# A change to a kernel

A Trainium2 kernel in Tile. Each change is traced through the code before it is run; then its result is given, and at the end why.

## The inputs

From the reference program:

~~~python
D_MODEL = 1024
BATCH = 1
SEQ = 512
DEPTH = 1
D_RNN = 1344
RNN_BLOCKS = 16
RNN_BLOCK_W = D_RNN // RNN_BLOCKS
RNN_CONV_W = 4
LRU_C = 8.0
N_HEADS = 16
N_KV = 4
HEAD_DIM = 64
GROUP = N_HEADS // N_KV
CMP_LEN = 32
CMP_STRIDE = 16
CMP_HIDDEN = 128
SEL_LEN = 64
N_SELECT = 16
WINDOW = 512
Q_BLOCK = 64
D_FF = 3 * D_MODEL
FFN_CONV_W = 3
EPS = 1e-6
NEG = -1e30
FORCE = 1e6
kernel_name = 'hybrid_rglru_nsa_convffn'
_drawn_inputs = setup_inputs
def setup_inputs(seed: int = 0) -> dict:
    key = jax.random.key(seed)
    k = jax.random.split(key, 28)
    def nrm(kk, shape, scale):
        return jax.random.normal(kk, shape, jnp.float32) * scale
    d, hd = D_MODEL, HEAD_DIM
    n_in = 2 * D_RNN + N_HEADS * hd + 6 * N_KV * hd + 3 * N_HEADS + 2 * d
    u = jax.random.uniform(k[9], (D_RNN,), jnp.float32, 0.9, 0.999)
    sg = u ** (1.0 / LRU_C)
    lam = jnp.log(sg) - jnp.log1p(-sg)
    return {
        'x': nrm(k[0], (BATCH, SEQ, d), 1.0),
        'norm1_g': 1.0 + nrm(k[1], (d,), 0.02),
        'w_in': nrm(k[2], (d, n_in), d ** -0.5),
        'rnn_conv_w': nrm(k[3], (RNN_CONV_W, D_RNN), RNN_CONV_W ** -0.5),
        'rnn_conv_b': nrm(k[4], (D_RNN,), 0.02),
        'rg_w_a': nrm(k[5], (RNN_BLOCKS, RNN_BLOCK_W, RNN_BLOCK_W), RNN_BLOCK_W ** -0.5),
        'rg_b_a': nrm(k[6], (D_RNN,), 0.02),
        'rg_w_x': nrm(k[7], (RNN_BLOCKS, RNN_BLOCK_W, RNN_BLOCK_W), RNN_BLOCK_W ** -0.5),
        'rg_b_x': nrm(k[8], (D_RNN,), 0.02),
        'lru_lambda': lam,
        'w_rnn_out': nrm(k[10], (D_RNN, d), D_RNN ** -0.5),
        'q_norm_g': 1.0 + nrm(k[11], (hd,), 0.02),
        'k_cmp_norm_g': 1.0 + nrm(k[12], (hd,), 0.02),
        'k_slc_norm_g': 1.0 + nrm(k[13], (hd,), 0.02),
        'k_win_norm_g': 1.0 + nrm(k[14], (hd,), 0.02),
        'cmp_pe_k': nrm(k[15], (CMP_LEN, hd), 0.1),
        'cmp_w1_k': nrm(k[16], (CMP_LEN * hd, CMP_HIDDEN), (CMP_LEN * hd) ** -0.5),
        'cmp_w2_k': nrm(k[17], (CMP_HIDDEN, hd), CMP_HIDDEN ** -0.5),
        'cmp_pe_v': nrm(k[18], (CMP_LEN, hd), 0.1),
        'cmp_w1_v': nrm(k[19], (CMP_LEN * hd, CMP_HIDDEN), (CMP_LEN * hd) ** -0.5),
        'cmp_w2_v': nrm(k[20], (CMP_HIDDEN, hd), CMP_HIDDEN ** -0.5),
        'w_attn_out': nrm(k[21], (N_HEADS * hd, d), (N_HEADS * hd) ** -0.5),
        'w_out': nrm(k[22], (d, d), d ** -0.5),
        'norm2_g': 1.0 + nrm(k[23], (d,), 0.02),
        'w_up': nrm(k[24], (d, 2 * D_FF), d ** -0.5),
        'ffn_conv_w': nrm(k[25], (FFN_CONV_W, 2 * D_FF), FFN_CONV_W ** -0.5),
        'ffn_conv_b': nrm(k[26], (2 * D_FF,), 0.02),
        'w_down': nrm(k[27], (D_FF, d), D_FF ** -0.5),
    }
def setup_inputs(seed=0):
    import zlib
    import numpy as np
    out = dict(_drawn_inputs(seed))
    spreads = {}
    factors = {'norm1_g': 6.662,
     'rg_b_a': 24.75,
     'rg_b_x': 8.0,
     'q_norm_g': 8.0,
     'k_cmp_norm_g': 50.155,
     'k_slc_norm_g': 8.0,
     'k_win_norm_g': 8.0,
     'cmp_pe_k': 8.0,
     'cmp_pe_v': 27.536,
     'norm2_g': 15.532,
     'ffn_conv_b': 15.375,
     'rnn_conv_b': 3.635}
    for name, (base, spread) in spreads.items():
        noise = np.random.default_rng([zlib.crc32(name.encode()), seed]).standard_normal(out[name].shape)
        drawn = base * np.exp(spread * noise) if base else spread * noise
        out[name] = jnp.asarray(drawn.astype(out[name].dtype))
    for name, factor in factors.items():
        out[name] = (out[name] * factor).astype(out[name].dtype)
    return out
~~~

## The kernel

This version passes the check below. Parts that the changes do not touch are left out, as marked.

~~~python
from contextlib import ExitStack, nullcontext
import numpy as np
import concourse.bass as bass
import concourse.tile as tile
from concourse import mybir
F32 = mybir.dt.float32
F32R = mybir.dt.float32r
I32 = mybir.dt.int32
AF = mybir.ActivationFunctionType
ALU = mybir.AluOpType
AX = mybir.AxisListType
PSUM = bass.MemoryType.PSUM
S = 512
D = 1024
D_RNN = 1344
D_FF = 3072
CH = 126
NCH = 11
NEG = -8e30
EPS = 1e-6
KO = D // 128
FC = D_FF // 128
# ... lines 23 to 26 left out
C_ID, C_ONE, C_MASK, C_CM, C_C01, C_BO, C_RM, C_HL = 0, 128, 256, 768, 896, 1024, 1026, 1030
NC_ = 1032
FILLS = [("q", 2), ("q", 3), ("qn", 1), ("k", 1), ("mga", 0), ("mga", 1), ("q", 4), ("q", 5), ("kf", 2), ("qn", 2),
         ("v", 1), ("mga", 2), ("q", 6), ("mga", 3), ("q", 7), ("qn", 3)]
# ... lines 31 to 42 stand in the diff
NPL = 6
DLAST = 2
SUM_AT, SUM_RATE = 20, ((43, 1.0), (66, 2.4), (82, 16.0), (116, 2.0), (999, 3.0))
WLEAD = 2
EARLY = "mmSSSmmSSmmm"
RNN_STEPS = ("rx0 rx1 rx2 rx3 rg0 rx4 rx5 rg1 scan0 rgate0 rgate1 rg2 rgate2 rgate3 rx6 gelu0 rx7 rgate4 rgate5 rg3 "
             "scan1 rx8 rx9 rgate6 rx10 rgate7 gelu1 rgate8 rg4 rg5 scan2 rgate9 gelu2")
# ... lines 50 to 55 stand in the diff
    p += [("w1v", 0, 1024), ("w1v", 1, 1024), ("q", 1, 1024), ("w2", 0, 192)]
    p += [("v0", 0, 912), ("v0", 1, 912), ("v0", 2, 608)]
    for k, c in FILLS:
        if k == "k":
            p += [("ks", c, 1024), ("kw", c, 1024)]
        elif k == "v":
            p += [("v1", 0, 1024), ("v1", 1, 1024)]
        elif k in ("q", "mga", "mgr"):
            p.append((k, c, 1024))
    p += [("ao", c, 1024) for c in range(8)]
# ... lines 66 to 77 stand in the diff
WIDX = {(n, c): i for i, (n, c, _) in enumerate(PLAN)}
def drain(g):
    while True:
        try:
# ... lines 82 to 86 left out
class Kern:
    def __init__(self, tc, nc, a, out):
        self.tc, self.nc, self.a, self.out = tc, nc, a, out
        self.wpos = 0
        self.wpri = 0
        self.pool_lo = False
# ... lines 93 to 99 stand in the diff
        raw = (rp or self.wp).tile([128, 1024], F32, name="wraw", bufs=1 if one else 2)
        hi = self.wp.tile([128, 1024], F32R, name="whi", bufs=3)
        lo = self.wp.tile([128, 1024], F32R, name="wlo", bufs=3)
        return raw, hi, lo
    def _wprep(self, i, rp=None, pri=None):
        nc = self.nc
        name, c, n = PLAN[i]
        more = self.rp2 if rp is None and i % 2 else None
        if name == "w2":
            raw = self.ea.tile([128, n], F32, name="w2r")
            hi, lo = (self.wp.tile([128, 1024], F32R, name=t, bufs=3) for t in ("whi", "wlo"))
        else:
# ... lines 112 to 118 stand in the diff
                 "u2": ((0, 512, s(0)), (512, 1024, s(1))),
                 "u3": ((0, 512, s(2)), (512, 1024, w[:, 512:1024]))}[name]
        else:
            q = ((0, n, w),)
        for o, e, src in q:
            dma = nc.sync.dma_start(raw[:, o:e], src)
        while self.sum_at <= i:
# ... lines 126 to 128 left out
        with self.tc.high_priority(self.wpri if pri is None else pri):
            self.last_hi = nc.scalar.copy(hi[:, :n], raw[:, :n])
            if self.pool_lo:
                for o in range(0, n, 256):
                    e = slice(o, min(o + 256, n))
                    nc.gpsimd.tensor_sub(lo[:, e], raw[:, e], hi[:, e].bitcast(F32))
            else:
                e = 512 if name == "rob" else n
                nc.vector.tensor_sub(lo[:, :e], raw[:, :e], hi[:, :e].bitcast(F32))
        if name == "rob":
            r = rows(NCH - 1)
            b = lambda x: x[:r, 512:].rearrange("p (m b c) -> p m b c", m=2, b=2)[:, :, 1]
            with self.tc.high_priority(HPRI):
                nc.vector.tensor_sub(b(hi), b(raw), b(hi).bitcast(F32))
        if name == "rg" and n == 1024:
            x = hi[:, 512:]
            with self.tc.high_priority(HPRI):
                nc.scalar.activation(x, x.bitcast(F32), AF.Copy, scale=self.cc[:, C_HL:C_HL + 1])
                nc.vector.scalar_tensor_tensor(x, lo[:, 512:].bitcast(F32), self.cc[:, C_HL + 1:C_HL + 2],
                                               x.bitcast(F32), ALU.mult, ALU.add)
        self.wready[(name, c)] = (hi, lo)
    def w(self, name, c, ahead=1):
        i = WIDX[(name, c)]
        while self.wpos <= min(i + ahead, len(PLAN) - 1):
            self._wprep(self.wpos)
            self.wpos += 1
        return self.wready.pop((name, c))
    def mm3(self, ps, wt, cols, rhs, first, last, rows=128):
        nc = self.nc
        wh, wl = (w[:rows, cols] for w in wt)
        xh, xl = (x[:rows] for x in rhs)
        nc.tensor.matmul(ps, wh, xh, start=first, stop=False)
        nc.tensor.matmul(ps, wh, xl, start=False, stop=False)
        nc.tensor.matmul(ps, wl, xh, start=False, stop=last)
    def proj_g(self, name, c):
        wt = self.w(name, c)
        ps = self.mmps()
        for k in range(KO):
            self.mm3(ps, wt, slice(128 * k, 128 * k + 128), (self.xh[:, k], self.xl[:, k]), k == 0, k == KO - 1)
            yield
        return ps
    def mmps(self):
        if self.early is None:
            return self.ps.tile([128, S], F32, name="mm", bufs=self.mmb)
        tag = EARLY[self.early]
        self.early += 1
        return self.ps.tile([128, S], F32, name="em", tag={"m": "mm", "S": "S"}[tag], bufs={"m": 2, "S": 3}[tag])
    def proj(self, name, c):
        return drain(self.proj_g(name, c))
    def split(self, hi, lo, src):
        self.nc.scalar.copy(hi, src)
        self.nc.vector.tensor_sub(lo, src, hi.bitcast(F32))
    def rsqrt(self, y, m, t):
        v = self.nc.vector
        v.tensor_scalar(y.bitcast(I32), m.bitcast(I32), -0.5, 1597463007.0, op0=ALU.mult, op1=ALU.add)
        v.tensor_mul(t, y, y)
        v.tensor_mul(t, t, m)
        v.scalar_tensor_tensor(t, t, -10.0 / 3, t, ALU.add, ALU.mult)
        v.scalar_tensor_tensor(y, t, 5.0, y, ALU.add, ALU.mult)
        v.tensor_mul(t, y, y)
        v.scalar_tensor_tensor(t, t, -0.5 * (3.0 / 8) ** 3, m, ALU.mult, ALU.mult)
        v.scalar_tensor_tensor(y, t, 1.5 * 3.0 / 8, y, ALU.add, ALU.mult)
    def norm_in(self, k, x, gcol):
        nc = self.nc
        g = self.pp[:, gcol + k:gcol + k + 1]
        nc.scalar.activation(self.xh[:, k], x, AF.Copy, scale=g)
        return nc.vector.scalar_tensor_tensor(self.xl[:, k], x, g, self.xh[:, k].bitcast(F32), ALU.mult, ALU.subtract)
    def norm_sq(self, k, x, pool):
# ... lines 197 to 200 left out
        else:
            sq = pool.tile([128, S], F32, name="sq", bufs=2)
            nc.scalar.activation(sq, x, AF.Square)
            nc.gpsimd.tensor_tensor(self.sqa, self.sqa, sq, ALU.add)
    def build(self):
        tc, nc, a = self.tc, self.nc, self.a
        tp = lambda name, **kw: tc.tile_pool(name=name, bufs=1, reuse_waits="tile", **kw)
        L = ExitStack()
        with L:
# ... lines 210 to 212 left out
            xp = self.xp = L.enter_context(tp("xp"))
            drp = self.drp = L.enter_context(tc.tile_pool(name="drp", bufs=1, space=bass.MemoryType.DRAM))
            self.mg = {}
            for n in ("mga", "mgr"):
                for c in range(8):
                    self.mg[n, c] = drp.tile([128, S], F32, name=f"{n}{c}")
# ... lines 219 to 225 left out
            self.xh = xp.tile([128, KO, S], F32R, name="xh")
            self.xl = xp.tile([128, KO, S], F32R, name="xl")
            R2 = ExitStack()
            with R2:
                with tp("at") as self.at, ExitStack() as at_ps, tc.manual_schedule(engines={mybir.EngineType.PE}):
                    self.ps = at_ps.enter_context(tp("psA", space=PSUM))
                    self.mmb = 2
# ... lines 233 to 239 left out
                    self.ot = otp.tile([128, KO, S], F32, name="ot")
# ... lines 241 to 250 left out
                self.ma = mgp.tile([128, KO, S], F32, name="ma")
                PB = ExitStack()
                self.ps = PB.enter_context(tp("psB", space=PSUM))
                self.mmb = 7
                with tp("xr") as self.xr:
                    self.attn_out()
            with tp("hgp", side="right") as self.hgp:
                self.hgh, self.hgl = {}, {}
                self.wpri = HPRI
                with tp("rnn") as self.rn:
# ... lines 261 to 268 stand in the diff
            with tp("ff") as self.ff, tc.manual_schedule(engines={mybir.EngineType.PE}):
                self.ffn()
            PB.close()
    def run(self, g):
        while True:
# ... lines 274 to 278 left out
    def norm1(self):
        nc, a, at = self.nc, self.a, self.ea
        self.queue = []
        self.gather = False
        self.ms_l = MS_L0
        x = at.tile([128, KO, S], F32, name="x")
# ... lines 285 to 287 left out
        wt = [self.wtiles(), self.wtiles()]
        n = 256
        c = [slice(n * j, n * j + n) for j in range(4)]
        for j in range(4):
            for i in range(2):
                nc.sync.dma_start(wt[i][0][:, c[j]], a["w"][i, :, c[j]])
# ... lines 294 to 298 left out
        for j in range(4):
            for i in range(2):
                k = 2 * j + i
                raw, hi, lo = wt[i]
                self.split(hi[:, c[j]], lo[:, c[j]], raw[:, c[j]])
                xl = self.norm_in(k, x[:, k], P_G1)
                if i == 1:
                    for kk in (k - 1, k):
                        for ps, w in zip(pss, wt):
                            self.mm3(ps, w[1:], slice(128 * kk, 128 * kk + 128), (self.xh[:, kk], self.xl[:, kk]),
                                     kk == 0, kk == KO - 1)
                if k == KO - 1:
# ... lines 311 to 314 left out
        for k in range(KO):
# ... lines 316 to 321 left out
            if k:
                with self.tc.issue_after(xl.ins):
                    nc.vector.tensor_tensor(sqa, sqa, sq, ALU.add)
        self.rstd2t = self.cst.tile([128, 4], F32, name="rstd2t")
        e = at.tile([128, 4, 128], F32, name="rse")
        def token_rstd():
            ms = msp[:, 0:8].rearrange("p (t c) -> p t c", t=4)
            for t in range(4):
                nc.tensor.matmul(ms[:, t], sqa[:, 128 * t:128 * t + 128], self.cc[:, C_ONE:C_ONE + 2],
# ... lines 331 to 333 left out
            with self.tc.high_priority(HPRI):
                nc.vector.tensor_scalar(m, ms[:, :, 0], 1.0 / D, EPS, op0=ALU.mult, op1=ALU.add)
                self.rsqrt(self.rstdt, m, w)
                nc.scalar.copy(e, self.rstdt.rearrange("p (t o) -> p t o", o=1).to_broadcast([128, 4, 128]))
            nc.vector.scalar_tensor_tensor(self.rstd2t, self.rstdt, 1.0 / 64, self.rstdt, ALU.mult, ALU.mult)
        def row_rstd():
# ... lines 340 to 342 left out
            with self.tc.high_priority(HPRI):
                nc.scalar.copy(self.rstd, pt)
        self.later(KO + MS1, token_rstd)
        self.later(KO + RT1, row_rstd)
        for c in range(2):
            pss.append(self.run(self.proj_g("vc", c)))
        return pss
    def before_heads(self, pss):
        nc, at = self.nc, self.at
        self.gkq = self.cst.tile([128, 3], F32, name="gkq")
        nc.vector.tensor_scalar(self.gkq, self.pp[:, P_KS:P_KS + 3], self.pp[:, P_QG:P_QG + 1], None, op0=ALU.mult)
# ... lines 354 to 373 left out
    def later(self, n, f, short=False):
        self.queue.append([n, f, short])
# ... lines 376 to 379 left out
    def due(self, n):
        while self.queue and self.queue[0][0] <= 0 and (n or not self.queue[0][2]):
# ... lines 382 to 385 left out
        return self.ps.tile(shape, F32, name="sp", tag=tag, bufs=n)
    def heads(self):
        fills = self.fills()
        self.ms_l = MS_L
        due = [0.0]
        def fill(n):
            due[0] += n
            while due[0] >= 1:
# ... lines 394 to 410 left out
        for h in range(16):
            nx = self.scores(h + 1) if h < 15 else iter(())
            at = self.attend(h, cur, mid)
            for step, ns in enumerate(STEPS):
# ... lines 415 to 420 left out
                for _ in range(ns):
                    next(nx, None)
                fill(FILL_RATE + FILL_MORE.get((h, step), 0))
            if h < 15:
                cur = drain(nx)
# ... lines 426 to 428 left out
    def fills(self):
        nc = self.nc
        for kind, c in FILLS:
            if kind == "q":
                yield from self.q_proj(c)
            elif kind == "qn":
                self.later(QN_L, lambda c=c: self.q_norm(c))
            elif kind == "k":
                yield from self.k_pair(c)
            elif kind == "kf":
                self.later(1, lambda c=c: self.k_fin(c, 0))
                self.later(4, lambda c=c: self.k_fin(c, 1))
            elif kind == "v":
                yield from self.v_pair(c)
            else:
                ps = yield from self.proj_g(kind, c)
                g = self.mgo.tile([128, S], F32, name="mgo", bufs=2)
                if kind == "mga":
                    nc.scalar.copy(g, ps)
# ... lines 448 to 451 left out
        nc, at = self.nc, self.ea
# ... lines 453 to 469 left out
        nc, at = self.nc, self.ea
        ch = getattr(self, "ch" + kind)
        ps = self.mmps()[:, 0:272].rearrange("p (s g i) -> p s g i", s=2, g=4)
# ... lines 473 to 500 left out
    def compress_out(self):
        nc, at, keep = self.nc, self.ea, self.at
        w2h, w2l = self.w("w2", 0)
        hk, (hv, hvl) = self.hk, self.hv
        ps = self.mmps()[:, 0:256].rearrange("p (g d) -> p g d", g=4)
# ... lines 506 to 514 left out
        ps = self.mmps()[:, 0:128]
# ... lines 516 to 523 left out
        def rest():
            ms = self.ps.tile([128, 128], F32, name="T", bufs=2)
            nc.tensor.matmul(ms, self.cc[:, C_ONE:C_ONE + 128], k2, start=True, stop=True)
            nc.vector.tensor_scalar(k2, ms, 1.0 / 128, EPS, op0=ALU.mult, op1=ALU.add)
            self.rsqrt(y, k2, t)
            nc.vector.scalar_tensor_tensor(kc, kc, self.gkq[:, 2:3], y, ALU.mult, ALU.mult)
            kv = kc.rearrange("p (g i) -> p g i", g=4)
            self.split(self.kcs[:, :, 0], self.kcs[:, :, 1], kv)
        self.later(2, rest)
    def head_ms(self, ps, dst):
        nc, at = self.nc, self.at
# ... lines 535 to 537 left out
        def rest():
            ms = self.short_ps([128, 4, 2])
            for t in range(4):
                nc.tensor.matmul(ms[:, t], sq[:, 128 * t:128 * t + 128], self.cc[:, C_BO:C_BO + 2], start=True, stop=True)
            nc.vector.tensor_copy(dst, ms)
        self.later(self.ms_l, rest, True)
    def head_rms(self, dst, msb, n, post):
        nc, at = self.nc, self.at
# ... lines 546 to 553 left out
        nc, at = self.nc, self.at
# ... lines 555 to 583 left out
        nc, at = self.nc, self.at
# ... lines 585 to 596 left out
        nc, at = self.nc, self.at
        ps = yield from self.proj_g("q", c)
# ... lines 599 to 613 left out
        nc, at = self.nc, self.at
# ... lines 615 to 646 left out
        nc, at = self.nc, self.at
# ... lines 648 to 650 left out
            ps = self.ps.tile([128, n], F32, name="mm", bufs=self.mmb)
# ... lines 652 to 661 left out
    def cmp_scores(self, g):
        nc, at = self.nc, self.at
        s = self.hd.tile([128, 4, 4, 32], F32, name="cs", bufs=1)
        lo = self.hd.tile([128, 4, 4, 32], F32, name="cl", bufs=1)
        for r2 in range(2):
            ps = self.ps.tile([128, 2, 4, 64], F32, name="S", bufs=3)
# ... lines 668 to 697 left out
    def cmp_probs(self, g):
        nc, at = self.nc, self.at
        p = self.cp
        T = self.ps.tile([128, S], F32, name="T", bufs=2)
# ... lines 702 to 715 left out
        nc, at = self.nc, self.at
# ... lines 717 to 729 left out
            ps = self.ps.tile([128, len(xs), n], F32, name="S", bufs=3)
# ... lines 731 to 749 left out
    def attend(self, h, s, mid):
        nc, at = self.nc, self.at
# ... lines 752 to 761 left out
        for bank in ([(0, 0)], [(0, 1), (0, 3)], [(1, 1), (1, 3)], [(1, 0)], [(0, 2), (1, 2)]):
            T = self.ps.tile([128, S], F32, name="T", bufs=2)
# ... lines 764 to 791 left out
        o = slice(64 * (h % 2), 64 * (h % 2) + 64)
        t = at.tile([128, S], F32, name="olo", tag="scr", bufs=2)
        nc.scalar.copy(t[0:64], O[64:128])
        nc.vector.tensor_tensor(self.ot[o, h // 2], O[0:64], t[0:64], ALU.add)
    def out_split(self, otl):
        self.oh = otl.tile([128, KO, S], F32R, name="oh")
        self.ol = otl.tile([128, KO, S], F32R, name="ol")
        for k in range(KO):
            self.split(self.oh[:, k], self.ol[:, k], self.ot[:, k])
    def renorm(self, k):
        nc = self.nc
        x = self.xr.tile([128, S], F32, name="xr", bufs=2)
# ... lines 804 to 806 left out
    def attn_out(self):
        nc, oh, ol = self.nc, self.oh, self.ol
        self.last_tab = self.last_exp
        for k in range(KO):
            nc.sync.dma_start(self.ma[:, k], self.mg["mga", k])
            nc.vector.tensor_mul(self.ma[:, k], self.ma[:, k], self.rstd)
            self.tab(self.ma[:, k], self.ma[:, k], AF.Sigmoid)
        for m in range(8):
            wt = self.w("ao", m)
            ps = self.ps.tile([128, S], F32, name="mm", bufs=self.mmb)
            for k in range(KO):
                self.mm3(ps, wt, slice(128 * k, 128 * k + 128), (oh[:, k], ol[:, k]), k == 0, k == KO - 1)
# ... lines 819 to 821 left out
            ins = nc.vector.tensor_mul(self.ma[:, m], ps, self.ma[:, m]).ins
            if m == 3:
                with self.tc.issue_after(ins):
                    self.c8 = self.lru_c8()
                    self.npw = self.cst.tile([128, 3 * FC + 8], F32, name="npw")
                    for j in range(3):
                        o = P_FW + (2 * j + 1) * FC
                        nc.vector.tensor_scalar(self.npw[:, j * FC:j * FC + FC], self.pp[:, o:o + FC], -1.0, None,
                                                op0=ALU.mult)
# ... lines 831 to 833 left out
    def lru_exp(self):
# ... lines 835 to 837 left out
        self.nc.vector.tensor_scalar(self.lt, lam, -1.0, None, op0=ALU.mult)
        self.nc.vector.tensor_tensor(self.lt, self.lt, lam, ALU.max)
        self.tab(self.ly, self.lt, AF.Exp, scale=-1.0)
    def lru_c8(self):
# ... lines 842 to 847 left out
        v.tensor_scalar(t, y, 2.0, None, op0=ALU.add)
# ... lines 849 to 851 left out
        v.tensor_scalar(y, t, 2.0 / 19, 2.0 / 17, op0=ALU.mult, op1=ALU.add)
        for n in range(15, 0, -2):
            v.tensor_mul(y, y, t)
            v.tensor_scalar(y, y, 2.0 / n, None, op0=ALU.add)
# ... lines 856 to 858 left out
        v.tensor_scalar(c8, t, 8.0, None, op0=ALU.mult)
        return c8
    def rnn(self):
# ... lines 862 to 866 left out
        def rx(c):
# ... lines 868 to 870 left out
            nc.scalar.copy(u[:, 3:], ps)
# ... lines 872 to 875 left out
            for j in range(3):
                nc.vector.scalar_tensor_tensor(xc, u[:, j:j + S], pc(P_CW, j * NCH + c), xc, ALU.mult, ALU.add)
            xch = rn.tile([128, S], F32R, name="xch", bufs=5)
            xcl = rn.tile([128, S], F32R, name="xcl", bufs=5)
            self.split(xch, xcl, xc)
            if (c ^ 1) < NCH:
                st[c ^ 1] = rn.tile([128, S], F32R, name="st", bufs=4)
                i = slice(0, 42) if c % 2 else slice(84, 126)
# ... lines 884 to 886 left out
        def gates(t, xs):
            wt = self.w("rg", t)
# ... lines 889 to 891 left out
            for o in range(n)[::-1]:
                for gi in range(2):
                    pss[o, gi] = self.ps.tile([128, S], F32, name="mm", bufs=self.mmb)
                    b = gi * n + o
                    self.mm3(pss[o, gi], wt, slice(128 * b, 128 * b + 128), xs[o][1:], True, n == 1, rows(2 * t + o))
            for o in range(n)[::-1]:
                c = 2 * t + o
                if n == 2:
                    for gi in range(2):
                        b = gi * n + o
                        nc.tensor.matmul(pss[o, gi], wt[0][0:126, 512 + 128 * b:640 + 128 * b], st[c][0:126],
# ... lines 903 to 908 left out
                res.append((c, r, iv))
            return res
        def scan(batch):
            av = {}
            for c, r, iv in batch:
# ... lines 914 to 918 left out
                nc.vector.scalar_tensor_tensor(r, tm, 1.0, r, ALU.add, ALU.mult)
            for c, r, iv in batch:
                self.tab(r, r, AF.Sqrt, scale=-1.0)
                nc.vector.tensor_mul(iv, iv, r)
                nc.vector.tensor_tensor_scan(iv, av[c], iv, 0.0, ALU.mult, ALU.add)
                hc[c] = iv
        def rgate(c):
            ps = self.proj("rgate", c)
            gs[c] = self.hgp.tile([128, S], F32, name="g", tag=f"l{c}")
            if c < 8:
                self.last_g = nc.scalar.copy(gs[c], ps)
            else:
                with self.tc.high_priority(HPRI):
# ... lines 932 to 934 left out
        def gelu(cs):
            for c in cs:
# ... lines 937 to 942 left out
                self.split(self.hgh[c][:n], self.hgl[c][:n], hg[:n])
                if c == NCH - 1:
                    self.hgb = self.hgp.tile([128, S], F32R, name="hgb")
                    nc.scalar.copy(self.hgb[:n], hg[:n])
# ... lines 947 to 949 left out
        for step in RNN_STEPS:
# ... lines 951 to 953 left out
            elif kind == "rg":
                hs[n] = gates(n, [xs[c] for c in range(2 * n, min(2 * n + 2, NCH))])
            elif kind == "scan":
                scan(sum((hs[t] for t in range(2 * n, 2 * n + 2)), []))
            elif kind == "rgate":
                rgate(n)
            else:
                gelu(range(4 * n, min(4 * n + 4, NCH)))
# ... lines 962 to 973 stand in the diff
            part(m, w, range(8))
        for step in MERGE:
            kind, m = step[:-1], int(step[-1])
            if kind == "roa":
                early(m)
            elif kind == "rob":
                wh, wl = self.w("rob", m)
            elif kind == "a":
                o = 256 * (m % 2)
                part(m, (wh[:, o:], wl[:, o:]), range(8, NCH - 1))
            else:
                for b, x in enumerate((self.hgh[NCH - 1], self.hgb)):
# ... lines 986 to 1010 stand in the diff
            nc.tensor.matmul(ms[:, t], self.sqa[:, 128 * t:128 * t + 128], self.cc[:, C_ONE:C_ONE + 2],
                             start=True, stop=True)
        small = lambda n: mr.tile([128, 4], F32, name=n)
        m, y, w = small("rsm"), small("rsy"), small("rsw")
        e = mr.tile([128, 4, 128], F32, name="rse")
        with self.tc.high_priority(HPRI):
            nc.vector.tensor_scalar(m, ms[:, :, 0], 1.0 / D, EPS, op0=ALU.mult, op1=ALU.add)
            self.rsqrt(y, m, w)
            nc.scalar.copy(e, y.rearrange("p (t o) -> p t o", o=1).to_broadcast([128, 4, 128]))
        ps.append(self.proj("up", FC))
        with self.tc.high_priority(HPRI):
            pt = self.ps.tile([128, S], F32, name="mm", bufs=self.mmb)
            for t in range(4):
                nc.tensor.transpose(pt[:, 128 * t:128 * t + 128], e[:, t], self.ident)
# ... lines 1025 to 1030 stand in the diff
        def first(j, h):
            if h == 0:
                self.ws[j] = self.drp.tile([128, 2048], F32, name=f"ws{j}")
            o = slice(64 * h, 64 * h + 64)
# ... lines 1035 to 1041 stand in the diff
                    first(js[n], h)
                    yield
            if 0 <= n - 1 < len(js):
                add(js[n - 1], slice(0, 64), a["wa"][js[n - 1]])
            if 0 <= n - 2 < len(js):
# ... lines 1047 to 1053 stand in the diff
        pc = lambda base, c: self.pp[:, base + c:base + c + 1]
        nu = 2 * FC
        f = [ff.tile([128, 8, S], F32, name="f0")]
        fs = lambda j: f[j // 8][:, j % 8]
        npw = self.npw
        def conv(src, c, neg=False):
            tap = lambda j: npw[:, j * FC + c - FC:j * FC + c - FC + 1] if neg else pc(P_FW, j * nu + c)
            y = ff.tile([128, S], F32, name="y", bufs=4)
            nc.scalar.activation(y, src, AF.Identity, bias=pc(P_FB, c), scale=tap(2))
            for j in (1, 0):
                n = 2 - j
                nc.vector.scalar_tensor_tensor(y[:, n:], src[:, 0:S - n], tap(j), y[:, n:], ALU.mult, ALU.add)
            return y
        def plain(c):
            ps = self.up0.pop(0) if self.up0 else self.proj("up", c)
            nc.vector.tensor_mul(ps, ps, self.rstd)
# ... lines 1070 to 1076 stand in the diff
            self.split(*SB[name], src)
        def prep(x, tmp):
            for k in range(KO):
                nc.vector.scalar_tensor_tensor(x[:, k], self.xn[:, k], pc(P_G2, k), self.rstd, ALU.mult, ALU.mult)
                if k % 4 == 3:
                    yield
            lo, hi = slice(0, 256), slice(256, 512)
            b11, b12, b21, b22 = x[:, 0:4, lo], x[:, 0:4, hi], x[:, 4:8, lo], x[:, 4:8, hi]
            t = lambda: tmp.tile([128, 4, 256], F32, name="t", bufs=3)
            op("b11", b11)
            t1 = t()
            nc.vector.tensor_sub(t1, b11, b12)
            yield
            op("t1", t1)
            t2 = t()
            nc.vector.scalar_tensor_tensor(t2, t1, -1.0, b22, ALU.mult, ALU.subtract)
            yield
            op("t2", t2)
            t3 = t()
            nc.vector.tensor_sub(t3, b22, b12)
            yield
            op("t3", t3)
            op("b22", b22)
            yield
            op("b21", b21)
            t4 = t()
            nc.vector.scalar_tensor_tensor(t4, t2, -1.0, b21, ALU.mult, ALU.subtract)
# ... lines 1104 to 1141 stand in the diff
        with self.tc.tile_pool(name="xt", bufs=1, reuse_waits="tile") as xt:
            x = xt.tile([128, KO, S], F32, name="xs")
            steps = prep(x, xt)
            for j in range(NPL):
# ... lines 1146 to 1148 left out
                gated(j, yg, plain(FC + j))
                next(steps, None)
            for _ in steps:
                pass
        f += [self.xp.tile([128, 8, S], F32, name="f" + t, tag=t) for t in ("xh", "xl")]
# ... lines 1154 to 1162 stand in the diff
    def down(self, fd, fs):
        nc = self.nc
        ps = [self.ps.tile([128, S], F32, name="mm", bufs=self.mmb) for _ in range(7)]
        ps.append(self.ps.tile([128, S], F32, name="misc"))
        ops = {}
        def get(k):
            w = self.w("dn", k, 2 if k < 2 else 1)
            h, l = (fd.tile([128, S], F32R, name=n, bufs=4) for n in ("fh", "fl"))
            nc.scalar.copy(h, fs(k))
            with self.tc.issue_after(self.last_sum.ins):
                nc.vector.tensor_sub(l, fs(k), h.bitcast(F32))
            ops[k] = (w, (h, l))
        def mm(m, k):
            w, x = ops[k]
            self.mm3(ps[m], w, slice(128 * m, 128 * m + 128), x, k == 0, k == FC - 1)
        get(0)
        get(1)
        for ms in (range(0, 4), range(4, 8)):
            for k in range(2):
                for m in ms:
                    mm(m, k)
        for k in range(2, FC - DLAST):
            get(k)
            for m in range(8):
                mm(m, k)
        for k in range(FC - DLAST, FC):
            get(k)
        for m in range(8):
            for k in range(FC - DLAST, FC):
                mm(m, k)
            o = self.ff.tile([128, S], F32, name="y", bufs=4)
            nc.vector.tensor_add(o, ps[m], self.xn[:, m])
            nc.sync.dma_start(self.out[:, m], o)
def lay_out(i):
    f = np.float32
    w_in = np.asarray(i["w_in"])
    sizes = [D_RNN, D_RNN, 1024] + [256] * 6 + [48, 1024, 1024]
    names = ["rx", "rgate", "q", "kc", "vc", "ks", "vs", "kw", "vw", "ng", "mgr", "mga"]
    wi, o = {}, 0
    for n, s in zip(names, sizes):
        wi[n] = w_in[:, o:o + s]
        o += s
    def kmaj(w):
        return w.reshape(-1, 128, w.shape[1]).transpose(1, 0, 2)
    chans = [slice(CH * c, min(CH * c + CH, D_RNN)) for c in range(NCH)]
    ro = np.zeros((128, NCH, 1024), f)
    for c, s in enumerate(chans):
        ro[:s.stop - s.start, c] = i["w_rnn_out"][s]
    def gate_block(w, co, ci):
        z = np.zeros((128, 128), f)
        for n in range(16):
            a0, a1 = max(84 * n, chans[ci].start), min(84 * n + 84, chans[ci].stop)
            b0, b1 = max(84 * n, chans[co].start), min(84 * n + 84, chans[co].stop)
            if a0 < a1 and b0 < b1:
                z[a0 - chans[ci].start:a1 - chans[ci].start, b0 - chans[co].start:b1 - chans[co].start] = \
                    w[n, a0 - 84 * n:a1 - 84 * n, b0 - 84 * n:b1 - 84 * n]
# ... lines 1219 to 1224 stand in the diff
            w = wi[n][:, chans[c]]
            if n == "rx":
                more = wi["rgate"][:, 1260:1304] if c == NCH - 1 else wi["rgate"][:, 1304 + 2 * c:1306 + 2 * c]
            else:
                more = wi["rgate"][:, 1324 + 2 * c:1326 + 2 * c]
            b = kmaj(np.concatenate([w, more], 1))
        elif n in ("q", "kc", "vc", "ks", "kw", "mgr", "mga"):
            b = kmaj(wi[n][:, 128 * c:128 * c + 128])
        elif n == "v0":
            v = np.concatenate([wi["vs"][:, :128], wi["vw"][:, :128], wi["ng"]], 1)
            b = kmaj(v)[:, 3 * c:3 * c + 3]
        elif n == "v1":
            v = np.concatenate([wi["vs"][:, 128:], wi["vw"][:, 128:]], 1)
            b = kmaj(v)[:, 4 * c:4 * c + 4]
        elif n in ("w1k", "w1v"):
            b = kmaj(np.asarray(i["cmp_w1_" + n[2]]))[:, 8 * c:8 * c + 8]
        elif n == "w2":
            w2k, w2v = np.asarray(i["cmp_w2_k"]), np.asarray(i["cmp_w2_v"])
            b = np.concatenate([w2k, w2k, w2v], 1)
        elif n == "ao":
            b = kmaj(np.asarray(i["w_attn_out"])[:, 128 * c:128 * c + 128])
        elif n == "rg":
            cs = range(2 * c, min(2 * c + 2, NCH))
            b = [gate_block(np.asarray(i[w]), co, co) for w in ("rg_w_a", "rg_w_x") for co in cs]
            if len(cs) == 2:
                for w in ("rg_w_a", "rg_w_x"):
                    for co in cs:
                        z = gate_block(np.asarray(i[w]), co, co ^ 1)
                        k = slice(84, 126) if co % 2 else slice(0, 42)
# ... lines 1254 to 1286 stand in the diff
    pp[:, P_G1:P_G1 + 8] = np.asarray(i["norm1_g"]).reshape(8, 128).T
    pp[:, P_G2:P_G2 + 8] = np.asarray(i["norm2_g"]).reshape(8, 128).T
    for col, n in ((P_KS, "k_slc_norm_g"), (P_KW, "k_win_norm_g"), (P_KC, "k_cmp_norm_g"), (P_QG, "q_norm_g")):
        pp[:, col] = np.tile(np.asarray(i[n]), 2)
    for c, s in enumerate(chans):
# ... lines 1292 to 1298 left out
    nu = 2 * FC
    for j in range(3):
        pp[:, P_FW + j * nu:P_FW + (j + 1) * nu] = np.asarray(i["ffn_conv_w"])[j].reshape(nu, 128).T
    pp[:, P_FB:P_FB + nu] = np.asarray(i["ffn_conv_b"]).reshape(nu, 128).T
    cc = np.zeros((128, NC_), f)
# ... lines 1304 to 1310 left out
    cc[:, C_CM:C_CM + 128] = np.where(ok, 0.0, NEG).reshape(128, 128)
    cc[:, C_C01:C_C01 + 128] = ok.reshape(128, 128)
# ... lines 1313 to 1317 left out
    def pe_pad(pe):
        p = np.asarray(pe).reshape(2, 8, 2, 64).transpose(2, 3, 1, 0).reshape(128, 1, 8, 2)
        z = np.zeros((128, 4, 8, 3), f)
        z[..., :2] = p
# ... lines 1322 to 1328 stand in the diff
    from concourse.bass_utils import run_bass_kernel_spmd
    nc = bacc.Bacc("TRN2", target_bir_lowering=False, num_devices=1)
    arrays = lay_out(inputs)
    aps = {k: nc.dram_tensor("in_" + k, v.shape, mybir.dt.from_np(v.dtype), kind="ExternalInput").ap()
           for k, v in arrays.items()}
    out = nc.dram_tensor("out_0", (128, KO, S), F32, kind="ExternalOutput").ap()
# ... lines 1335 to 1337 left out
    y = np.asarray(r.results[0]["out_0"])
    return np.ascontiguousarray(y.transpose(1, 0, 2).reshape(D, S).T)[None]
~~~

## The check

Each version is built for the chip and then run in the instruction-level simulator with its race detector on. The run must end, and the outputs must be finite and agree with the reference within bounds. A version can fail by a data race, a semaphore race, a deadlock, NaN or inf, wrong values, a read of memory that it has not written, or a refusal by the build. The simulator fills memory that was never written with NaN and refuses most reads of bytes that still belong to an earlier tile. Tile gives a tile its slot at its first write; tiles of one tag take their slots in the order in which the code first writes them, while other ready work may be reordered; a deadlock over slots is found when the kernel is built.

## Change 1, to the kernel above

~~~diff
--- before.py
+++ after.py
@@ -31,12 +31,12 @@
 FILLS += [("mga", 4), ("kf", 3)] + [("mga", c) for c in range(5, 8)] + [("mgr", c) for c in range(8)]
 FILL_RATE = 1.8
 PRO = 5
-FILL_MORE = {(0, 0): 2, (0, 1): 1.5, (1, 5): 0.8, (4, 0): 0.8, (4, 1): 1.5, (4, 2): 1.2, (4, 3): 0.5, (7, 3): 1, (8, 0): 2, (12, 1): 2}
+FILL_MORE = {(0, 0): 2, (0, 1): 1.5, (1, 5): 0.8, (4, 0): 0.8, (4, 1): 1.5, (4, 2): 1.2, (4, 3): 0.5, (7, 3): 1, (8, 0): 2, (12, 1): 2, (14, 5): 1, (15, 0): 1}
 FILL_CP = 1.2
 LAG = 2
 STEPS = (1, 1, 2, 2, 0, 0)
 CMP_AT, CSTEP = 3, 4
-MS_L0, MS_L, KL1, KL2, QN_L = 4, 3, 12, 14, 6
+MS_L0, MS_L, KL1, KL2, QN_L = 4, 3, 14, 16, 6
 MS1, RT1, SQ_W = 2, 8, 4
 VP0 = 4
 HPRI = 200
@@ -50,6 +50,7 @@
 RNN_STEPS = [(s.rstrip("0123456789"), int(s.lstrip("abcdefghijklmnopqrstuvwxyz"))) for s in RNN_STEPS.split()]
 MERGE = ("roa0 roa1 roa2 rob0 a0 a1 roa3 b0 b1 roa4 rob1 a2 b2 roa5 a3 b3 roa6 rob2 a4 b4 a5 b5 roa7 rob3 "
          "a6 b6 a7 b7").split()
+MP = [4 * (m % 2) + m // 2 for m in range(8)]
 def weight_plan():
     p = [("kc", 0, 1024), ("kc", 1, 1024), ("vc", 0, 1024), ("vc", 1, 1024)]
     p += [("ks", 0, 1024), ("kw", 0, 1024), ("w1k", 0, 1024), ("w1k", 1, 1024), ("q", 0, 1024)]
@@ -66,12 +67,15 @@
     p += [(k, c, 256 if (k, c) == ("rg", 5) else 1024) for k, c in RNN_STEPS if k not in ("scan", "gelu")]
     for step in MERGE:
         p += [(step[:3], int(step[3:]), 1024)] if step[:2] == "ro" else []
-    p += [("wo", c, 1024) for c in range(8)]
+    def pairs(a, b):
+        q = [("u1", a, 1024), ("u2", a, 1024)]
+        for j in range(a, b):
+            q += [("u1", j + 1, 1024), ("u2", j + 1, 1024)] * (j + 1 < b) + [("u3", j, 1024), ("u4", j, 512)]
+        return q
+    p += pairs(FC, FC + 4)
     for j in range(NPL):
         p += [("up", j, 1024), ("up", FC + j, 1024)]
-    p += [("u1", NPL, 1024), ("u2", NPL, 1024)]
-    for j in range(NPL, FC):
-        p += [("u1", j + 1, 1024), ("u2", j + 1, 1024)] * (j + 1 < FC) + [("u3", j, 1024), ("u4", j, 512)]
+    p += pairs(NPL, FC)
     p += [("dn", c, 1024) for c in range(24)]
     return p
 PLAN = weight_plan()
@@ -93,7 +97,7 @@
         self.wready = {}
         self.sum_steps = self.sums()
         self.sum_at = SUM_AT
-        self.sum_done = NPL - 1
+        self.sum_done = set()
         self.rp2 = None
     def wtiles(self, rp=None, one=True):
         one = one and rp is not None
@@ -112,7 +116,7 @@
             raw, hi, lo = self.wtiles(rp or more, more is None)
         w = self.a["w"][i, :, :n]
         if name in ("u1", "u2", "u3"):
-            while self.sum_done < c:
+            while c not in self.sum_done:
                 next(self.sum_steps)
             s = lambda n: self.ws[c][32 * n:32 * n + 32].rearrange("r (p x) -> (r p) x", p=4)
             q = {"u1": ((0, 512, w[:, 0:512]), (512, 1024, s(3))),
@@ -261,8 +265,6 @@
                     self.rnn()
                 self.wpri = 0
                 with tp("mrg") as self.mr:
-                    self.mh = self.mr.tile([128, KO, S], F32R, name="mh")
-                    self.ml = self.mr.tile([128, KO, S], F32R, name="ml")
                     self.merge()
                     self.xn = mgp.tile([128, KO, S], F32, name="xn", tag="ma")
                     self.w_out()
@@ -962,12 +964,44 @@
     def merge(self):
         nc, mr = self.nc, self.mr
         sg, ps = {}, {}
+        mr.tile([128, 8], F32, name="mpad")
+        SB = self.SB = {}
+        for n, (t, h) in enumerate([(t, h) for t in ("b11", "t1", "t2", "t3", "b22", "b21", "t4") for h in "hl"]):
+            if n < 6:
+                if n % 3 == 0:
+                    tag = "xh" if n == 0 else "xl"
+                    room = self.xp.tile([128, KO * S], F32R, name="m" + tag, tag=tag)
+                o = 8 + 1024 * (n % 3)
+                x = room[:, o:o + 1024].rearrange("p (k t) -> p k t", k=4)
+            else:
+                x = mr.tile([128, 4, 256], F32R, name="m" + t + h)
+            SB.setdefault(t, []).append(x)
+        def op(name, k, src):
+            h, l = SB[name]
+            self.split(h[:, k], l[:, k], src)
+        def prep(k, x1, x2):
+            lo, hi = slice(0, 256), slice(256, 512)
+            v = nc.vector
+            if x2 is None:
+                op("b11", k, x1[:, lo])
+                v.tensor_sub(x1[:, lo], x1[:, lo], x1[:, hi])
+                op("t1", k, x1[:, lo])
+                return
+            t2 = mr.tile([128, 256], F32, name="mt", bufs=2)
+            v.scalar_tensor_tensor(t2, x1[:, lo], -1.0, x2[:, hi], ALU.mult, ALU.subtract)
+            op("t2", k, t2)
+            v.tensor_sub(x1[:, hi], x2[:, hi], x1[:, hi])
+            op("t3", k, x1[:, hi])
+            op("b22", k, x2[:, hi])
+            op("b21", k, x2[:, lo])
+            v.scalar_tensor_tensor(t2, t2, -1.0, x2[:, lo], ALU.mult, ALU.subtract)
+            op("t4", k, t2)
         def part(m, w, cs):
             for i, c in enumerate(cs):
                 self.mm3(ps[m], w, slice(128 * i, 128 * i + 128), (self.hgh[c], self.hgl[c]), c == 0, False, CH)
         def early(m):
             sg[m] = mr.tile([128, S], F32, name="sg", bufs=5)
-            nc.sync.dma_start(sg[m], self.mg["mgr", m])
+            nc.sync.dma_start(sg[m], self.mg["mgr", MP[m]])
             w = self.w("roa", m)
             self.tab(sg[m], sg[m], AF.Sigmoid)
             ps[m] = self.ps.tile([128, S], F32, name="mm", bufs=self.mmb)
@@ -986,25 +1020,30 @@
                     i = 512 + 256 * (m % 2) + 128 * b
                     nc.tensor.matmul(ps[m], wh[:CH, i:i + 128], x[:CH], start=False, stop=(b == 1))
                 nc.vector.tensor_mul(sg[m], ps[m], sg[m])
-                nc.vector.tensor_add(sg[m], sg[m], self.ma[:, m])
-                self.split(self.mh[:, m], self.ml[:, m], sg[m])
+                nc.vector.tensor_add(sg[m], sg[m], self.ma[:, MP[m]])
+                prep(m // 2, sg[m - m % 2], sg[m] if m % 2 else None)
     def w_out(self):
         nc, mr = self.nc, self.mr
-        for m in range(8):
-            wt = self.w("wo", m)
-            ps = self.ps.tile([128, S], F32, name="mm", bufs=self.mmb)
-            for k in range(KO):
-                self.mm3(ps, wt, slice(128 * k, 128 * k + 128), (self.mh[:, k], self.ml[:, k]), k == 0, k == KO - 1)
-            xr = mr.tile([128, S], F32, name="xr", bufs=2)
-            nc.sync.dma_start(xr, self.a["x"][:, m])
-            nc.vector.tensor_add(self.xn[:, m], ps, xr)
+        man = self.tc.manual_schedule(engines={mybir.EngineType.PE})
+        man.__enter__()
+        def rest(j, r0, r1):
+            self.rest(j, r0, r1)
+            for m, r, f in ((2 * (j - FC), r0, nc.vector.tensor_add), (2 * (j - FC) + 1, r1, nc.vector.tensor_sub)):
+                xr = mr.tile([128, S], F32, name="xr", bufs=2)
+                nc.sync.dma_start(xr, self.a["x"][:, m])
+                f(self.xn[:, m], xr, r)
+        with self.tc.tile_pool(name="sd", bufs=1, reuse_waits="tile") as self.sd:
+            part = self.seed(FC, 3)
+            for j in range(FC, FC + 4):
+                nx = self.seed(j + 1) if j + 1 < FC + 4 else None
+                rest(j, *part)
+                part = nx
+        self.xh, self.xl = (self.xp.tile([128, KO, S], F32R, name=n + "2", tag=n) for n in ("xh", "xl"))
         for m in range(8):
             self.norm_in(m, self.xn[:, m], P_G2)
         for m in range(8):
             self.norm_sq(m, self.xn[:, m], mr)
         self.wpri = HPRI
-        man = self.tc.manual_schedule(engines={mybir.EngineType.PE})
-        man.__enter__()
         ps = [self.proj("up", 0)]
         ms = self.ps.tile([128, S], F32, name="misc")[:, 0:8].rearrange("p (t c) -> p t c", t=4)
         for t in range(4):
@@ -1025,6 +1064,47 @@
             nc.scalar.copy(self.rstd, pt)
         man.__exit__(None, None, None)
         self.up0 = ps
+    def prod(self, ps, w, o, name, start=False, ks=range(4)):
+        nc = self.nc
+        for k in ks:
+            c = slice(o + 128 * k, o + 128 * k + 128)
+            xh, xl = (x[:, k] for x in self.SB[name])
+            nc.tensor.matmul(ps, w[0][:, c], xh, start=start and k == 0, stop=False, skip_group_check=True)
+            nc.tensor.matmul(ps, w[0][:, c], xl, start=False, stop=False, skip_group_check=True)
+            nc.tensor.matmul(ps, w[1][:, c], xh, start=False, stop=(k == 3), skip_group_check=True)
+    def seed(self, j, late=4):
+        nc = self.nc
+        r0 = self.ps.tile([128, S], F32, name="mm", bufs=self.mmb)
+        r1 = self.ps.tile([128, S], F32, name="mm", bufs=self.mmb)
+        a, d, c, e = r0[:, 0:256], r0[:, 256:512], r1[:, 0:256], r1[:, 256:512]
+        w = self.w("u1", j, WLEAD)
+        self.prod(a, w, 0, "b11", True)
+        if late == 4:
+            self.prod(c, w, 512, "t2", True)
+            w = self.w("u2", j, WLEAD)
+            self.prod(d, w, 512, "t1")
+            self.prod(e, w, 0, "t3")
+        else:
+            w2 = self.w("u2", j)
+            self.prod(d, w2, 512, "t1")
+            for ks in (range(late), range(late, 4)):
+                self.prod(c, w, 512, "t2", True, ks)
+                self.prod(e, w2, 0, "t3", False, ks)
+        with self.tc.high_priority(HPRI):
+            ad = self.sd.tile([128, S], F32, name="ad", bufs=2)
+            ac = self.sd.tile([128, 256], F32, name="ac", bufs=2)
+            nc.scalar.copy(ad, r0)
+            nc.vector.tensor_tensor(ac, c, ad[:, 0:256], ALU.add)
+            nc.vector.tensor_tensor(d, d, ac, ALU.add)
+            nc.vector.tensor_tensor(c, e, ac, ALU.add)
+            self.last_sum = nc.vector.tensor_tensor(e, c, ad[:, 256:512], ALU.add)
+        return r0, r1
+    def rest(self, j, r0, r1):
+        w = self.w("u3", j, WLEAD)
+        self.prod(r0[:, 256:512], w, 0, "b22")
+        self.prod(r0[:, 0:256], w, 512, "b21")
+        w = self.w("u4", j, WLEAD)
+        self.prod(r1[:, 0:256], w, 0, "t4")
     def sums(self):
         nc, a = self.nc, self.a
         self.ws = {}
@@ -1035,7 +1115,7 @@
             nc.sync.dma_start(self.ws[j][o], a["wi"][j, o])
         def add(j, o, src):
             nc.gpsimd.dma_start(self.ws[j][o], src, accum_op=ALU.add, max_dma_last_dim=8192)
-        js = list(range(NPL, FC))
+        js = [*range(FC, FC + 4), *range(NPL, FC)]
         for n in range(len(js) + 3):
             for h in range(2):
                 if n < len(js):
@@ -1047,7 +1127,7 @@
                 add(js[n - 2], slice(96, 128), self.ws[js[n - 2]][32:64])
             if 0 <= n - 3 < len(js):
                 add(js[n - 3], slice(64, 96), self.ws[js[n - 3]][96:128])
-                self.sum_done = js[n - 3]
+                self.sum_done.add(js[n - 3])
             yield
     def ffn(self):
         nc, ff = self.nc, self.ff
@@ -1070,7 +1150,8 @@
             return conv(ps, c)
         def gated(j, yg, yv):
             nc.gpsimd.tensor_mul(fs(j), yg, yv)
-        SB = {}
+        SB = self.SB = {}
+        self.sd = ff
         ff.tile([128, 8], F32, name="opad")
         def op(name, src):
             SB[name] = [ff.tile([128, 4, 256], F32R, name=name + h) for h in ("h", "l")]
@@ -1104,38 +1185,8 @@
             yield
             op("t4", t4)
             yield
-        def prod(ps, w, o, name, start=False):
-            for k in range(4):
-                c = slice(o + 128 * k, o + 128 * k + 128)
-                xh, xl = (x[:, k] for x in SB[name])
-                nc.tensor.matmul(ps, w[0][:, c], xh, start=start and k == 0, stop=False, skip_group_check=True)
-                nc.tensor.matmul(ps, w[0][:, c], xl, start=False, stop=False, skip_group_check=True)
-                nc.tensor.matmul(ps, w[1][:, c], xh, start=False, stop=(k == 3), skip_group_check=True)
-        def seed(j):
-            r0 = self.ps.tile([128, S], F32, name="mm", bufs=self.mmb)
-            r1 = self.ps.tile([128, S], F32, name="mm", bufs=self.mmb)
-            a, d, c, e = r0[:, 0:256], r0[:, 256:512], r1[:, 0:256], r1[:, 256:512]
-            w = self.w("u1", j, WLEAD)
-            prod(a, w, 0, "b11", True)
-            prod(c, w, 512, "t2", True)
-            w = self.w("u2", j, WLEAD)
-            prod(d, w, 512, "t1")
-            prod(e, w, 0, "t3")
-            with self.tc.high_priority(HPRI):
-                ad = ff.tile([128, S], F32, name="ad", bufs=2)
-                ac = ff.tile([128, 256], F32, name="ac", bufs=2)
-                nc.scalar.copy(ad, r0)
-                nc.vector.tensor_tensor(ac, c, ad[:, 0:256], ALU.add)
-                nc.vector.tensor_tensor(d, d, ac, ALU.add)
-                nc.vector.tensor_tensor(c, e, ac, ALU.add)
-                self.last_sum = nc.vector.tensor_tensor(e, c, ad[:, 256:512], ALU.add)
-            return r0, r1
         def rest(j, r0, r1):
-            w = self.w("u3", j, WLEAD)
-            prod(r0[:, 256:512], w, 0, "b22")
-            prod(r0[:, 0:256], w, 512, "b21")
-            w = self.w("u4", j, WLEAD)
-            prod(r1[:, 0:256], w, 0, "t4")
+            self.rest(j, r0, r1)
             yg = conv(r0, j)
             nc.scalar.activation(yg, yg, AF.Gelu_apprx_tanh)
             gated(j, yg, conv(r1, FC + j, True))
@@ -1154,9 +1205,9 @@
         ff.tile([128, 56], F32, name="fpad")
         with self.tc.tile_pool(name="fd", bufs=1, reuse_waits="tile") as fd:
             self.rp2 = fd
-            part = seed(NPL)
+            part = self.seed(NPL)
             for j in range(NPL, FC):
-                nx = seed(j + 1) if j + 1 < FC else None
+                nx = self.seed(j + 1) if j + 1 < FC else None
                 rest(j, *part)
                 part = nx
             self.down(fd, fs)
@@ -1219,6 +1270,11 @@
         return z
     def up(c):
         return kmaj(np.asarray(i["w_up"])[:, 128 * c:128 * c + 128])
+    def rows2(j):
+        if j < FC:
+            return up(j), up(FC + j)
+        o = 256 * (j - FC)
+        return [kmaj(np.asarray(i["w_out"])[:, x:x + 128]) for x in (o, o + 128)]
     W = np.zeros((len(PLAN), 128, 1024), f)
     for t, (n, c, cols) in enumerate(PLAN):
         if n in ("rx", "rgate"):
@@ -1254,33 +1310,32 @@
                         b.append(np.concatenate([z[k], z[k], z[k], np.zeros((2, 128), f)]))
             b = np.stack(b, 1)
         elif n == "roa":
-            b = ro[:, :8, 128 * c:128 * c + 128]
+            b = ro[:, :8, 128 * MP[c]:128 * MP[c] + 128]
         elif n == "rob":
-            b = [ro[:, k, 128 * m:128 * m + 128] for m in (2 * c, 2 * c + 1) for k in (8, 9)]
-            for m in (2 * c, 2 * c + 1):
+            ms = MP[2 * c:2 * c + 2]
+            b = [ro[:, k, 128 * m:128 * m + 128] for m in ms for k in (8, 9)]
+            for m in ms:
                 r = ro[:84, 10, 128 * m:128 * m + 128]
                 z = np.zeros((2, 128), f)
                 b += [np.concatenate([r, r[h:h + 42], z]) for h in (0, 42)]
             b = np.stack(b, 1)
-        elif n == "wo":
-            b = kmaj(np.asarray(i["w_out"])[:, 128 * c:128 * c + 128])
         elif n == "up":
             b = up(c)
         elif n == "u1":
-            b = np.concatenate([up(c)[:, 0:4], np.zeros((128, 4, 128), f)], 1)
+            b = np.concatenate([rows2(c)[0][:, 0:4], np.zeros((128, 4, 128), f)], 1)
         elif n == "u2":
             continue
         elif n == "u3":
-            b = np.concatenate([np.zeros((128, 4, 128), f), up(c)[:, 4:8]], 1)
+            b = np.concatenate([np.zeros((128, 4, 128), f), rows2(c)[0][:, 4:8]], 1)
         elif n == "u4":
-            b = up(FC + c)[:, 4:8]
+            b = rows2(c)[1][:, 4:8]
         else:
             b = np.asarray(i["w_down"])[128 * c:128 * c + 128]
         W[t, :, :cols] = b.reshape(128, cols)
-    w0 = np.zeros((FC, 4, 128, 4, 128), f)
-    wa = np.zeros((FC, 2, 128, 4, 128), f)
-    for j in range(NPL, FC):
-        g, v = up(j), up(FC + j)
+    w0 = np.zeros((FC + 4, 4, 128, 4, 128), f)
+    wa = np.zeros((FC + 4, 2, 128, 4, 128), f)
+    for j in range(NPL, FC + 4):
+        g, v = rows2(j)
         w0[j] = np.stack([g[:, 0:4], v[:, 0:4], g[:, 4:8], g[:, 0:4]])
         wa[j] = np.stack([v[:, 0:4], v[:, 4:8]])
     pp = np.zeros((128, NP_), f)
@@ -1322,7 +1377,7 @@
         return z
     x = np.asarray(i["x"])[0].T.reshape(8, 128, S).transpose(1, 0, 2)
     arrays = {"w": W, "pp": pp, "cc": cc, "pek": pe_pad(i["cmp_pe_k"]), "pev": pe_pad(i["cmp_pe_v"]),
-              "x": x, "wi": w0.reshape(FC, 128, 2048), "wa": wa.reshape(FC, 64, 2048)}
+              "x": x, "wi": w0.reshape(FC + 4, 128, 2048), "wa": wa.reshape(FC + 4, 64, 2048)}
     return {k: np.ascontiguousarray(v) for k, v in arrays.items()}
 def kernel(**inputs):
     import concourse.bacc as bacc
~~~

### Trace

1. Hunks in order.
- `FILL_MORE` gains (14,5) and (15,0). `KL1, KL2` go 12, 14 to 14, 16.
- `MP` is added: [0,4,1,5,2,6,3,7].
- Plan: eight `wo` entries become `pairs(FC, FC+4)`, 16 entries, placed before the `up` entries. `sum_done` becomes a set.
- `mh`, `ml` (32 KiB in `mrg`) go. `merge` puts operands in two tiles of `xp` tags `xh`, `xl` and eight 4 KiB tiles of `mr`, plus `mt` x2.
- `w_out` uses `seed`/`rest` with pool `sd`, then new `xh2`, `xl2`. PE manual schedule starts earlier.
- `prod`, `seed`, `rest` become methods. `js` gains 24..27. Host arrays `wi`, `wa`, `roa`, `rob`, `u1`..`u4` follow.

2. Later `KL1`, `KL2`: could a K norm be queued past its reader? The `later` calls that use them are in lines left out, as is the code that counts the queue down. The new `FILL_MORE` entries only advance the fill generator in heads 14 and 15. Nothing printed shows an inversion, but nothing printed closes it either; this remains as a risk.

3. Plan order from `pairs(24,28)`: u1/24, u2/24, u1/25, u2/25, u3/24, u4/24, u1/26, u2/26, u3/25, u4/25, ..., u3/27, u4/27. Code order is seed 24, seed 25, rest 24, seed 26, and so on to rest 27, so consumption matches. Names are unique: (`u1`,24..27) against (`u1`,6..23), and `up` entries are a different name.

4. Weight slots: `whi`/`wlo` have three. `self.w("u1",24,2)` prepares up to u1/25. In `late=3`, `w2 = self.w("u2", j)` has lead 1 and adds nothing new. Slots hold u1/24, u2/24, u1/25, and both `w` and `w2` are held until the last `ks`. Then `self.w("u1",25,2)` prepares u2/25 and u3/24 in the slots of u1/24 and u2/24, whose matmuls stand earlier in PE program order. At the end, u4/27 with lead 2 prepares up/0 and up/24, three again. No cycle arises here.

5. Are sums ready for 24..27? `while c not in self.sum_done: next(self.sum_steps)` forces them. `js = [*range(FC, FC + 4), *range(NPL, FC)]` yields 24 first, and `self.sum_done.add(js[n - 3])` runs after all three adds. The old comparison would have broken with this order; the set handles it. `wi` has FC+4 entries of 128x2048 and `wa` FC+4 of 64x2048, so index 27 is inside.

6. Sums algebra with w0 = [A11, A21, A12, A11]: chunk 0 = A11+A21, chunk 1 = A21+A22, chunk 3 = A11+A21+A22, chunk 2 = A12+chunk 3. With the second row negated, these are Winograd's S3, -S1, -S2, S4. So r1 ends as the negated second row. `w_out` uses `nc.vector.tensor_sub` with `f(self.xn[:, m], xr, r)`, giving x - r1 = x + C2. r0 is added. The sign closes.

7. Rows: `rows2(24)` takes `w_out` columns 0:128 and 128:256, and rest writes m = 0 and 1; j=27 writes 6 and 7, columns 768:1024. These match.

8. `prep` against the block scheme: even m gives b11 = x1 lo, then x1 lo becomes b11-b12 = t1. Odd m gives t2 = -t1-b22, t3 = b22-b12 from the still original x1 hi, b22, b21, and t4 = -t2-b21. These are the formulas of the FFN `prep`. Every overwrite is exact in place and follows its readers, and Tile tracks that.

9. K pairing: m=0,1 are blocks 0,4 at k=0; m=2,3 are 1,5; m=6,7 are 3,7. So x1 is rows k and x2 rows 4+k, matching `w[:,0:4]`/`w[:,4:8]`. `mgr`, `ma`, `roa` and both halves of `rob` all use `MP`; `o = 256 * (m % 2)` and `i = 512 + 256 * (m % 2)` select the position of m in the pair. No unpermuted use of the loop m remains.

10. `sg` slots: five, and sg0 now lives to b1. `roa5` is the first to need sg0's slot; the order is b1, roa4, rob1, a2, b2, roa5. `roa6` needs sg1 (b1), `roa7` needs sg2, freed by b3, which precedes roa6. No slot waits for a later step. `mt` has two, each ended within its odd step.

11. Rooms: n=0..2 (b11h, b11l, t1h) are in `mxh` at 8, 1032, 2056, ending at 3080 of 4096; n=3..5 (t1l, t2h, t2l) in `mxl` alike. n=6..13 are eight `mr` tiles. Does the reuse of `xh` clobber? The old `xh` readers are the `rx`/`rgate` projections, earlier in program; the room takes the slot after their release. `xh2`/`xl2` first get written by `norm_in` after all products, and `proj("up",0)` then reads `self.xh`, already rebound. The unused gaps are never read: `prod` takes only `x[:, k]`.

12. PSUM: `a` starts bank r0, `d` overwrites where bits are clear. In `late=3`, c starts r1 only at k=0 (`start and k == 0`); e for k=0..2 follows, then c k=3 and e k=3 without a start. The Trainium skill's PSUM page says a `first_mm` clears the whole bank's bits, so a second start on r1 would lose e; none occurs. `rest` accumulates on Vector-written columns whose bits matmuls had set, as that page allows. At most four of seven `mm` slots are live.

13. Could manual PE order deadlock? Seed 24 needs `sb` tiles from b6, b7, whose matmuls are earlier; c's k=3 needs t2 from b7, also earlier. Rest 24 needs u3/24 prepared with seed 25. `ad`, `ac`, `xr` have two slots with readers before reuse. `xn` in tag `ma` is first written after the last `ma` read at b7.

14. Legality: each Vector add takes one PSUM input; `f(xn, xr, r)` reads r from PSUM only. Products go to one bank with 256 columns. The F32R operands are written by `split`, as others are.

15. Space: `mrg` loses 32 KiB, gains 32 + 2 KiB + 32 bytes, and `sd` adds 2·2+2·1 = 6 KiB. The growth is about 8 KiB; the total cannot be formed, with pools left out.

16. `ffn` sets `self.SB` and `self.sd = ff` before `self.seed(NPL)`, so no stale operands or closed pool is used.

17. Weighing: the riskiest new access is the reuse of `xh`/`xl` slots, closed by tag order and by rebinding after the last `prod`. The remaining doubts are unseen K lag lines and space. The forecast is a pass.

Verdict before the run: it passes the check (chance of passing: 82 in 100).

### Result

The version passed the check.

## Why change 1 passed

A near version deadlocked:

~~~text
DeadlockException: Deadlock detected!
Tile sg_6327 (needed by I-6328, InstDMACopy from kernel.py::1004) is waiting for a slot of tag 'sg' (without tag= or offset=, a tile's tag is its name) of pool 'mrg' (bufs=5); all of that tag's slots are held by sg_6088, sg_6122, sg_6156, sg_6209, sg_6270.
Tile mxh_6078 (needed by I-6247, InstTensorCopy from kernel.py::183) is waiting for a slot of tag 'xh' of pool 'xp' (bufs=1); all of that tag's slots are held by xh_92.
Tile xr_6893 (needed by I-6894, InstDMACopy from kernel.py::1033) is waiting for a slot of tag 'xr' (without tag= or offset=, a tile's tag is its name) of pool 'mrg' (bufs=2); all of that tag's slots are held by xr_6762, xr_6765.
[cut]
~~~

From that version to this one:

~~~diff
--- before.py
+++ after.py
@@ -1039,4 +1039,5 @@
                 rest(j, *part)
                 part = nx
+        self.xh, self.xl = (self.xp.tile([128, KO, S], F32R, name=n + "2", tag=n) for n in ("xh", "xl"))
         for m in range(8):
             self.norm_in(m, self.xn[:, m], P_G2)
~~~

The place most likely to break was the reuse of tag `xh` (and `xl`), which has one slot in `xp`. `merge` requests `room` with `tag=tag`, so `mxh` can take the slot only when the first `xh` tile is released, and a release waits for every accessor of that tile. Tile makes a tile's release depend on all of its accessors, and the message shows the slot still held by `xh_92`.

The passing version rebinds `self.xh, self.xl` to new tiles in `w_out`, after the last `rest`. `norm_in` and `proj("up", 0)` then access the new tiles. The first tile's accesses end before `merge`, and the order in the tag is old `xh`, `mxh`, `xh2`.

Without the line, `norm_in` writes the old tile. Its input `xn` comes from products that read `b11`, `t1` and `t2`, which lie in the `room` tiles. So `mxh` waits for `xh_92`, and `xh_92` waits for work behind `mxh`. The message states the first half: "Tile mxh_6078 ... held by xh_92".

The waits on `sg` and `xr` are likely consequences: `op("b11", k, x1[:, lo])` reads an `sg` tile and cannot run, so five `sg` slots stay held, and `xr` tiles wait for products that never come. Tile finds this while building, so no program results.

On a chip. No chip run of this version is shown, and a pass in the simulator leaves that open.

The trace in hindsight. The forecast was right. Step 11 decided it: `xh2`/`xl2` are written by `norm_in` after all products, and `self.xh` is "already rebound"; step 17 names that reuse as the riskiest access. The near version's message confirms it.

Step 4 is false in one detail: "u4/27 with lead 2 prepares up/0 and up/24". The call for u3/27, with lead 2, already prepared up/0; u4/27 adds only up/24. The three slots still hold u4/27, up/0 and up/24, so its conclusion stands.

Step 2 rested on left-out lines and step 15 on a total that could not be formed; the pass settles both for this build and simulator run.

To carry over. When a change gives a one-slot tag to a temporary tile between two uses of an older tile, check that every use after the temporary goes to a newly requested tile, since one late access through the old name keeps the slot held, and closes a cycle when that access depends on the temporary.
